# A change to a kernel

A Trainium2 kernel in Tile for eight cores. Each change is traced through the code before it is run; then its result is given, and at the end why.

## The inputs

From the reference program:

~~~python
D_MODEL = 1024
BATCH = 1
SEQ = 512
DEPTH = 1
EPS = 1e-6
ROPE_THETA = 10000.0
NEG_INF = -1e30
SWA_HEADS = 8
SWA_KV_HEADS = 2
SWA_GROUP = SWA_HEADS // SWA_KV_HEADS
SWA_HEAD_DIM = 64
SWA_WINDOW = 128
SWA_BLOCK = 128
MLA_HEADS = 8
MLA_Q_RANK = 256
MLA_KV_RANK = 128
MLA_NOPE_DIM = 64
MLA_ROPE_DIM = 32
MLA_V_DIM = 64
MLA_QK_DIM = MLA_NOPE_DIM + MLA_ROPE_DIM
MLA_Q_BLOCK = 128
SWA_WIDTH = SWA_HEADS * SWA_HEAD_DIM
MLA_WIDTH = MLA_HEADS * MLA_V_DIM
MIX_WIDTH = SWA_WIDTH + MLA_WIDTH
IN_SIZES = (SWA_HEADS * SWA_HEAD_DIM,
            SWA_KV_HEADS * SWA_HEAD_DIM,
            SWA_KV_HEADS * SWA_HEAD_DIM,
            MLA_Q_RANK,
            MLA_KV_RANK,
            MLA_ROPE_DIM)
IN_WIDTH = int(sum(IN_SIZES))
IN_SPLITS = tuple(int(v) for v in np.cumsum(IN_SIZES)[:-1])
PEER_HEADS = 8
PEER_N_KEYS = 128
PEER_EXPERTS = PEER_N_KEYS * PEER_N_KEYS
PEER_QUERY_DIM = 256
PEER_HALF_DIM = PEER_QUERY_DIM // 2
PEER_TOPK = 16
PEER_TOKEN_BLOCK = 128
def setup_float32(seed: int = 0) -> dict:
    key = jax.random.key(0)
    ks = jax.random.split(key, 20)
    f32 = jnp.float32
    nrm = lambda k, shape, s: jax.random.normal(k, shape, f32) * s
    L, D = DEPTH, D_MODEL
    return {
        "x": nrm(ks[0], (BATCH, SEQ, D), 1.0),
        "c": nrm(ks[1], (BATCH, D), 1.0),
        "w_ada": nrm(ks[2], (L, D, N_MOD * D), D ** -0.5),
        "b_ada": nrm(ks[3], (L, N_MOD * D), 0.01),
        "w_in": nrm(ks[4], (L, D, IN_WIDTH), D ** -0.5),
        "swa_sink": nrm(ks[5], (L, SWA_HEADS), 0.5),
        "mla_q_norm": 1.0 + nrm(ks[6], (L, MLA_Q_RANK), 0.02),
        "w_mla_q_up": nrm(ks[7], (L, MLA_Q_RANK, MLA_HEADS * MLA_QK_DIM), MLA_Q_RANK ** -0.5),
        "mla_kv_norm": 1.0 + nrm(ks[8], (L, MLA_KV_RANK), 0.02),
        "w_mla_kv_up": nrm(ks[9], (L, MLA_KV_RANK, MLA_HEADS * (MLA_NOPE_DIM + MLA_V_DIM)), MLA_KV_RANK ** -0.5),
        "out_norm_swa": 1.0 + nrm(ks[10], (L, SWA_WIDTH), 0.02),
        "out_norm_mla": 1.0 + nrm(ks[11], (L, MLA_WIDTH), 0.02),
        "w_out": nrm(ks[12], (L, MIX_WIDTH, D), MIX_WIDTH ** -0.5),
        "w_peer_query": nrm(ks[13], (L, D, PEER_HEADS * PEER_QUERY_DIM), D ** -0.5),
        "peer_sub_keys": nrm(ks[14], (L, PEER_HEADS, 2, PEER_N_KEYS, PEER_HALF_DIM), PEER_HALF_DIM ** -0.5),
        "peer_expert_u": nrm(ks[15], (L, PEER_EXPERTS, D), D ** -0.5),
        "peer_expert_v": nrm(ks[16], (L, PEER_EXPERTS, D), PEER_HEADS ** -0.5),
        "final_norm": 1.0 + nrm(ks[17], (D,), 0.02),
    }
def setup_float32(seed=0):
    import zlib
    import numpy as np
    out = dict(_drawn_inputs(seed))
    spreads = {}
    factors = {'b_ada': 2.931,
     'swa_sink': 8.0,
     'mla_q_norm': 8.0,
     'mla_kv_norm': 4.85,
     'out_norm_swa': 68.386,
     'out_norm_mla': 72.682,
     'final_norm': 24.993,
     'w_peer_query': 4.53,
     'peer_sub_keys': 4.682,
     'peer_expert_u': 5.101,
     'peer_expert_v': 4.53}
    for name, (base, spread) in spreads.items():
        noise = np.random.default_rng([zlib.crc32(name.encode()), seed]).standard_normal(out[name].shape)
        drawn = base * np.exp(spread * noise) if base else spread * noise
        out[name] = __import__('jax').numpy.asarray(drawn.astype(out[name].dtype))
    for name, factor in factors.items():
        out[name] = (out[name] * factor).astype(out[name].dtype)
    return out
def setup_inputs():
    return {k: jnp.asarray(v).astype(jnp.bfloat16) for k, v in setup_float32(0).items()}
~~~

## The kernel

This version passes the check below. Parts that the changes do not touch are left out, as marked.

~~~python
import ml_dtypes
import numpy as np
import concourse.bass as bass
import concourse.tile as tile
from concourse import mybir
F32, F16, BF16, U32 = mybir.dt.float32, mybir.dt.float16, mybir.dt.bfloat16, mybir.dt.uint32
ACT = mybir.ActivationFunctionType
OP = mybir.AluOpType
AX = mybir.AxisListType
GROUPS = [list(range(8))]
EPS = 1e-6
def input_shard_spec():
    cores = ("core_a", "core_b", "hbm")
    return {
        "w_ada": (None, None, cores),
# ... lines 16 to 28 left out
def constants():
# ... lines 30 to 40 left out
    return dict(
# ... lines 42 to 44 left out
        f16=np.concatenate([np.eye(128), sel, np.tile(np.arange(16), (128, 1)), rot], 1).astype(np.float16),
    )
def kernel(tc, ins, outs):
    nc = tc.nc
    pid = nc.partition_id()
    out = outs[0]
    K = {k: nc.inline_tensor(v, name="table_" + k) for k, v in constants().items()}
    def exchange(dst, src, kind, pattern, stream=None):
        with tc.collective(replica_groups=GROUPS, shared_outs=[dst], sems=1, stream=stream) as cc:
            (recv,) = cc.sems
            inc = cc.remote_dma_broadcast_einops(dst, src, remote_sem=recv, **{kind: pattern})
            cc.wait_inc(recv, inc, acquire=[dst])
    def rstd(out_ap, sum_ap, n):
        p = out_ap.shape[0]
        nc.scalar.activation(out_ap, sum_ap, ACT.Ln, bias=epsc[0:p, :], scale=1.0 / n)
        nc.scalar.activation(out_ap, out_ap, ACT.Exp, scale=-0.5)
    with tc.sbuf_pool(name="const", bufs=1) as cp, tc.psum_pool(name="ps", bufs=6) as pp, tc.psum_pool(
        name="pt", bufs=2
    ) as ptp, tc.sbuf_pool(name="stage", bufs=8) as sp:
        uT = cp.tile([128, 8, 2048], BF16, name="uT")
        wq = cp.tile([128, 8, 256], BF16, name="wq")
        keysT = cp.tile([128, 2, 128], BF16, name="keysT")
        ident = cp.tile([128, 128], F32, name="ident")
        cb = cp.tile([128, 512], BF16, name="cb")
        cf = cp.tile([128, 288], F16, name="cf")
        onesb = cp.tile([128, 128], BF16, name="onesb")
        mod = cp.tile([128, 6, 8], F32, name="mod")
# ... lines 72 to 77 stand in the diff
        h2T = [cp.tile([128, 8, 32], F16, name=f"h2T{g}") for g in range(2)]
        modall = cp.tile([48, 128], F32, name="modall")
        latall = cp.tile([128, 8, 256], F16, name="latall")
        oalls = [cp.tile([128, 8, 32], F16, name=f"oall{g}") for g in range(2)]
        h2all = [cp.tile([128, 8, 256], F16, name=f"h2all{g}") for g in range(2)]
        recvs = [cp.tile([128, 3, 32], F16, name=f"recv{g}") for g in range(2)]
        grs = [cp.tile([128, 8, 16, 32], F16, name=f"gr{g}") for g in range(2)]
        prs = [cp.tile([128, 512], F16, name=f"pr{n}") for n in range(3)]
        actg = [cp.tile([128, 16, 8, 32], F16, name="actg0")]
        scores = [cp.tile([128, 4, 128], F32, name="scores")]
        ijgs = [cp.tile([128, 3, 2, 16], F16, name=f"ijg{g}") for g in range(2)]
        iotaC = cp.tile([128, 128, 16], F16, name="iotaC")
        yalls = [cp.tile([128, 1024], BF16, name=f"yall{n}") for n in range(2)]
        def after(tile_elem, event_elem):
# ... lines 92 to 98 stand in the diff
            crow = ep.tile([8, 128], BF16, name="crow")
            bada = ep.tile([6, 128], BF16, name="bada")
            xo = ep.tile([64, 1024], BF16, name="xo")
            wqup = ep.tile([128, 2, 128], BF16, name="wqup")
            wkv = ep.tile([128, 128], BF16, name="wkv")
            sink = ep.tile([128, 1], BF16, name="sink")
            w_out = ep.tile([128, 8, 1024], BF16, name="w_out")
            wa = [sp.tile([128, 2, 768], BF16, name="stage") for _ in range(4)]
            order = tc.manual_schedule(
                engines={
                    mybir.EngineType.PE,
                    mybir.EngineType.Activation,
                    mybir.EngineType.DVE,
                    mybir.EngineType.SP,
                    mybir.EngineType.Pool,
                }
# ... lines 115 to 146 stand in the diff
            crowf = ep.tile([8, 128], F32, name="rowf")
            nc.vector.tensor_copy(crowf[:], crow[:])
            ccol_p = pp.tile([128, 512], F32, name="ps")
            nc.tensor.transpose(ccol_p[:, 0:8], crowf[:], ident[0:8, 0:8])
            ccol = ep.tile([128, 8], F32, name="ccol")
            nc.vector.tensor_copy(ccol[:], ccol_p[:, 0:8])
            cact = ep.tile([128, 8], F16, name="cact")
            sg = ep.tile([128, 8], F32, name="sg")
            nc.scalar.activation(sg[:], ccol[:], ACT.Exp, scale=-1.0)
            nc.vector.tensor_scalar(sg[:], sg[:], 1.0, None, OP.add)
            nc.vector.reciprocal(sg[:], sg[:])
            nc.vector.tensor_tensor(cact[:], sg[:], ccol[:], OP.mult)
            mod_p = pp.tile([128, 512], F32, name="ps")
            for k in range(8):
                for m in range(6):
                    nc.tensor.matmul(
                        mod_p[:, m : m + 1],
                        lhsT=wa[k // 2][:, k % 2, 128 * m : 128 * m + 128],
                        rhs=cact[:, k : k + 1],
                        start=(k == 0 and m == 0),
                        stop=(k == 7),
                        skip_group_check=True,
                    )
            modc = ep.tile([128, 6], F32, name="modc")
            nc.vector.tensor_copy(modc[:], mod_p[:, 0:6])
            modr_p = pp.tile([128, 512], F32, name="ps")
            nc.tensor.transpose(modr_p[0:6, 0:128], modc[:], ident[:])
# ... lines 174 to 181 stand in the diff
            for i in range(7):
# ... lines 183 to 188 stand in the diff
            nc.sync.dma_start(out=sink[:], in_=ins["swa_sink"][0:1, :].to_broadcast([128, 1]))
            for t in range(4):
                nc.sync.dma_start(
                    out=xo[16 * t : 16 * t + 16, :], in_=ins["x"][0, bass.ds(pid * 16 + 128 * t, 16), :]
                )
            raws = []
            def load_u(q, event):
                raw = sp.tile([128, 2, 1024], BF16, name="stage")
                if event is not None:
                    after(raw[0:1, 0, 0:1], event)
                nc.sync.dma_start(
                    out=raw[:],
                    in_=ins["peer_expert_u"][0, 256 * q : 256 * q + 256, :].rearrange("(e p) d -> p e d", p=128),
                )
                raws.append(raw)
            load_u(0, None)
            ss = ep.tile([128, 4], F32, name="ss")
            rs = ep.tile([128, 4], F32, name="rs")
            hT = ep.tile([128, 8, 512], F16, name="x")
            def square(t):
                if t % 2 == 0:
                    nc.scalar.activation(xn[:, t, :], x[:, t, :], ACT.Square, accum_out=ss[:, t : t + 1])
                else:
                    nc.vector.scalar_tensor_tensor(
                        xn[:, t, :], x[:, t, :], 1.0, x[:, t, :], OP.mult, OP.mult, accum_out=ss[:, t : t + 1]
                    )
            def norm(t):
                rstd(rs[:, t : t + 1], ss[:, t : t + 1], 1024)
                nc.vector.tensor_scalar(xn[:, t, :], x[:, t, :], rs[:, t : t + 1], None, OP.mult)
            def turn_x(t):
                for k in range(8):
                    nc.tensor.transpose(
                        xt_p[k // 2][:, k % 2, 128 * t : 128 * t + 128], xn[:, t, 128 * k : 128 * k + 128], ident16
                    )
            cols_p = pp.tile([128, 512], F32, name="ps")
            nc.tensor.transpose(cols_p[:, 0:11], rowf[:], ident[0:11, 0:11])
# ... lines 225 to 254 stand in the diff
                        hT[:, k, :], xt_p[k // 2][:, k % 2, :], sc1[:, k : k + 1], mod[:, 0, k : k + 1], OP.mult, OP.add
                    )
                else:
                    nc.scalar.activation(
                        hT[:, k, :],
                        xt_p[k // 2][:, k % 2, :],
                        ACT.Identity,
# ... lines 262 to 270 stand in the diff
            kT, qT, kvn = (qks[:, a, :] for a in range(3))
            qTa, kTa = qks[0:64, 4, :], qks[0:64, 5, :]
            pq = pp.tile([128, 512], F32, name="ps")
# ... lines 274 to 288 stand in the diff
                        skip_group_check=True,
                    )
# ... lines 291 to 298 stand in the diff
            )
            kr = ep.tile([128, 4, 16], F16, name="kr")
            nc.vector.tensor_tensor(
                kr[64:128],
                lat_p[64:128, 3, :].rearrange("p (t f) -> p t f", t=4),
                ropet[64:128, 2, :].rearrange("p (t f) -> p t f", t=4)[:, :, bass.ds(pid * 16, 16)],
                OP.mult,
            )
# ... lines 307 to 320 stand in the diff
                lats[:, 1:3, :], latg[:, 1:3, :], latr[:, 1:2, :].to_broadcast([128, 2, 64]), OP.mult
            )
            exchange(latall[:], lats[:].rearrange("p a b -> p (a b)"), "repeat", "R p f -> S p R f", stream="lat")
            lat = latall[:].rearrange("p r (a t f) -> p a t r f", a=4, t=4)
            def load_keys():
                nc.sync.dma_start(out=wq[:], in_=ins["w_peer_query"][0].rearrange("(k p) n -> p k n", p=128))
                nc.sync.dma_start(out=keys[:], in_=ins["peer_sub_keys"][0, 0].rearrange("a n d -> n a d"))
            keys = ep.tile([128, 2, 128], BF16, name="keys")
            sent = lats[0:1, 2, 0:1]
            load_u(1, sent)
            load_u(2, None)
            def load_w_out(pieces):
                for q, ab in pieces:
                    nc.sync.dma_start(
                        out=w_out[64 * ab : 64 * ab + 64, 4 * q : 4 * q + 4, :],
                        in_=ins["w_out"][0, 512 * ab + 256 * q : 512 * ab + 256 * q + 256, :].rearrange(
# ... lines 337 to 344 stand in the diff
                if et is None:
                    return None
                p = ptp.tile([128, 8, 128], BF16, name="pt")
                for k in range(8):
                    nc.tensor.transpose(p[:, k, :], raws[et // 2][:, et % 2, 128 * k : 128 * k + 128], identb)
                return p, uT[:, :, 128 * et : 128 * et + 128]
            def fill_out(job, by="a"):
                if job is None:
                    return
                p, dst = job
                if by == "b":
                    nc.scalar.copy(dst[:, 0:4], p[:, 0:4])
                    nc.vector.tensor_copy(dst[:, 4:8], p[:, 4:8])
                elif by == "d":
                    nc.vector.tensor_copy(dst, p[:])
                else:
                    nc.scalar.copy(dst, p[:])
            def fillers(n, by="a"):
                for i in range(n):
# ... lines 364 to 370 stand in the diff
            nc.tensor.matmul(p[:], lhsT=rot16, rhs=qk[:], start=True, stop=True)
            rb = ep.tile([128, 512], F16, name="tmp", bufs=3)
# ... lines 373 to 390 stand in the diff
            nc.vector.tensor_scalar(sinkf[:, 1:2], sink[:], 8.0, None, OP.mult)
            scB = 96.0 ** -0.5
            vB = ep.tile([128, 4, 64], F16, name="vB")
            class Half:
                pass
            def begin(g):
                h = Half()
                h.g = g
                h.stat = ep.tile([128, 12, 2], F32, name="stat", bufs=2)
                h.PB = ep.tile([128, 2, 512], F16, name="PB", bufs=2)
# ... lines 401 to 403 left out
                h.oT = ep.tile([128, 8, 2, 16], F16, name="oT", bufs=2)
# ... lines 405 to 410 left out
            def scores_a(h):
                h.sA = []
                for i in range(2):
                    n = 2 * h.g + i
                    lo, w = h.spans[i]
                    p = pp.tile([128, 512], F32, name="ps")
# ... lines 417 to 425 left out
                    for m, (col, mk) in enumerate(masks):
# ... lines 427 to 429 left out
                            rhs=maskb[:, mk : mk + 128],
                            start=False,
                            stop=(m == len(masks) - 1),
                            skip_group_check=True,
                        )
                    h.sA.append(p)
            def max_a(h):
                for i in range(2):
                    m, nm = (h.stat[:, a, i : i + 1] for a in (4, 5))
# ... lines 439 to 452 stand in the diff
                for i in range(2):
                    w = h.spans[i][1]
                    nc.vector.tensor_scalar(
                        h.PA[:, i, 0:w], h.PA[:, i, 0:w], h.stat[:, 7, i : i + 1], None, OP.mult
                    )
            def turn_a(h):
                p = pp.tile([128, 2, 384], F16, name="ps")
                for i in range(2):
                    w = h.spans[i][1]
# ... lines 462 to 469 left out
            def out_a(h):
                oa = pp.tile([128, 512], F32, name="ps")
                for i in range(2):
                    lo, w = h.spans[i]
                    for j in range(w // 128):
                        nc.tensor.matmul(
                            oa[0:64, 128 * i : 128 * i + 128],
                            lhsT=vA[:, lo + j, :],
                            rhs=h.PAT[:, i, 128 * j : 128 * j + 128],
                            start=(j == 0),
                            stop=(j == w // 128 - 1),
                        )
                nc.scalar.copy(h.oT[0:64], tok(oa[0:64, 0:256]))
            def scores_b(h):
                h.sB = []
                for i in range(2):
                    t = 2 * h.g + i
                    p = pp.tile([128, 512], F32, name="ps")
# ... lines 488 to 491 left out
            def softmax_b(h):
                for i in range(2):
                    m, nm, z = (h.stat[:, a, i : i + 1] for a in range(3))
                    p = h.sB[i]
                    nc.vector.reduce_max(m, p[:], AX.X)
                    nc.vector.tensor_scalar(nm, m, -scB, None, OP.mult)
                    nc.scalar.activation(h.PB[:, i, :], p[:], ACT.Exp, bias=nm, scale=scB, accum_out=z)
            def scale_b(h):
                for i in range(2):
                    nc.vector.reciprocal(h.stat[:, 3, i : i + 1], h.stat[:, 2, i : i + 1])
                    nc.vector.tensor_scalar(h.PB[:, i, :], h.PB[:, i, :], h.stat[:, 3, i : i + 1], None, OP.mult)
            def turn_b(h):
                ps = [pp.tile([128, 2, 256], F16, name="ps") for _ in range(2)]
                for j2 in range(2):
                    for i in range(2):
                        for j in range(2):
                            c = 128 * (2 * j2 + j)
                            nc.tensor.transpose(
                                ps[j2][:, j, 128 * i : 128 * i + 128], h.PB[:, i, c : c + 128], ident16
                            )
                nc.scalar.copy(h.PBT[:, 0:2, :], ps[0][:])
                nc.vector.tensor_copy(h.PBT[:, 2:4, :], ps[1][:])
            def out_b(h):
                ob = pp.tile([128, 512], F32, name="ps")
# ... lines 516 to 519 left out
                nc.vector.tensor_copy(h.oT[64:128], tok(ob[64:128, 0:256]))
                exchange(
                    oalls[h.g][:], h.oT[:].rearrange("p s t f -> p s (t f)"), "rearrange", "R P S F -> S P R F",
                    stream="heads",
                )
            bc = lambda a: a.unsqueeze(2).to_broadcast([128, 8, 32])
            bm = lambda a: a.unsqueeze(1).to_broadcast([128, 8, 32])
            def mix(h, meanwhile=lambda: None):
                oall = oalls[h.g]
                og = ep.tile([128, 8, 32], F16, name="og", bufs=2)
                osq = ep.tile([128, 8, 32], BF16, name="osq", bufs=2)
                nc.scalar.activation(osq[:], oall[:], ACT.Square)
                meanwhile()
                nc.vector.tensor_tensor(og[:], oall[:], bc(gmix), OP.mult)
                p = pp.tile([128, 512], F32, name="ps")
                for r in range(8):
                    nc.tensor.matmul(p[:, 0:32], lhsT=halfb, rhs=osq[:, r, :], start=(r == 0), stop=(r == 7))
                mr = ep.tile([128, 32], F32, name="mr", bufs=2)
                rstd(mr[:], p[:, 0:32], 512)
                h.og, h.mr = og, mr
            def mix_end(h):
                h.mixT = ep.tile([128, 8, 32], F16, name="mixT", bufs=2)
                nc.vector.tensor_tensor(h.mixT[:], h.og[:], bm(h.mr[:]), OP.mult)
            def residual(h):
                xg = x2T[:, :, 32 * h.g : 32 * h.g + 32]
                xf = ep.tile([128, 8, 32], F32, name="xf")
                xp = pp.tile([128, 8, 32], F32, name="ps")
                for n in range(8):
                    for r in range(8):
                        nc.tensor.matmul(
                            xp[:, n, :],
                            lhsT=w_out[:, r, 128 * n : 128 * n + 128],
# ... lines 552 to 555 left out
                nc.vector.tensor_tensor(xf[:], xp[:], bc(mod[:, 2, :]), OP.mult)
                nc.vector.tensor_tensor(xg, xf[:], xoT[:, :, 32 * h.g : 32 * h.g + 32], OP.add)
            def second_norm(h, meanwhile=lambda: None):
                xg = x2T[:, :, 32 * h.g : 32 * h.g + 32]
                xsq = ep.tile([128, 8, 32], BF16, name="xsq", bufs=2)
                nc.scalar.activation(xsq[:], xg, ACT.Square)
                x2s = ep.tile([128, 8, 32], F32, name="x2s")
                nc.vector.tensor_tensor(x2s[:], xg, bc(sc2[:]), OP.mult)
                p = pp.tile([128, 512], F32, name="ps")
                for n in range(8):
                    nc.tensor.matmul(p[:, 0:32], lhsT=onesb[:], rhs=xsq[:, n, :], start=(n == 0), stop=(n == 7))
                r2 = ep.tile([128, 32], F32, name="r2", bufs=2)
                rstd(r2[:], p[:, 0:32], 1024)
                meanwhile()
                nc.vector.tensor_tensor(x2s[:], x2s[:], bm(r2[:]), OP.mult)
                nc.vector.tensor_tensor(h2T[h.g][:], x2s[:], bc(mod[:, 3, :]), OP.add)
                exchange(
                    h2all[h.g][:],
                    h2T[h.g][:].rearrange("p a b -> p (a b)"),
                    "repeat",
                    "R p f -> S p R f",
                    stream="h2",
                )
# ... lines 579 to 585 left out
            def queries_mm(g):
                held[g] = [pp.tile([128, 512], F32, name="ps") for _ in range(2)]
# ... lines 588 to 596 left out
            def queries_a(g, pool):
                qh = pool.tile([128, 2, 256], F16, **spare(pool, "qh"))
                for a in range(2):
                    nc.scalar.copy(
# ... lines 601 to 604 left out
            def queries_b(g):
                qh = held[g]
                p = pp.tile([128, 4, 128], F32, name="ps")
# ... lines 608 to 616 left out
                nc.scalar.copy(scores[g][:], p[:])
# ... lines 618 to 632 left out
            def find(g, pool):
# ... lines 634 to 642 left out
                nc.vector.tensor_tensor(
                    cand[:],
                    vals[:, 0:2, :].unsqueeze(3).to_broadcast([128, 2, 16, 16]),
                    vals[:, 2:4, :].unsqueeze(2).to_broadcast([128, 2, 16, 16]),
# ... lines 647 to 661 left out
                nc.vector.tensor_tensor(e[:], best[:], best[:, :, 0:1].to_broadcast([128, 2, 16]), OP.subtract)
                nc.scalar.activation(e[:], e[:], ACT.Tanh, scale=0.5)
                pq = pool.tile([128, 4, 16], U32, name="pq")
                nc.vector.tensor_scalar(pq[:, 0:2, :], pos[:], 4, None, OP.logical_shift_right)
                nc.vector.tensor_scalar(pq[:, 2:4, :], pos[:], 15, None, OP.bitwise_and)
                pqf = pool.tile([128, 4, 16], F16, name="pqf")
                nc.vector.tensor_copy(pqf[:], pq[:])
                yield
                eq = pool.tile([128, 4, 16, 16], F16, **spare(pool, "eq"))
                wide = lambda a: a.to_broadcast([128, 4, 16, 16])
# ... lines 672 to 677 left out
                nc.vector.tensor_scalar(em[:], e[:], -1.0, 1.0, OP.mult, OP.add)
                nc.vector.tensor_tensor(eq[:], eq[:], wide(idxf[:].unsqueeze(2)), OP.mult)
# ... lines 680 to 686 left out
                nc.vector.scalar_tensor_tensor(e[:], e[:], 1.0, em[:], OP.add, OP.mult)
                nc.vector.tensor_reduce(z[:, :, 0], e[:], AX.X, OP.add)
                nc.vector.reciprocal(z[:], z[:])
                nc.vector.tensor_tensor(ijg[:, 2], e[:], z[:].to_broadcast([128, 2, 16]), OP.mult)
# ... lines 691 to 696 left out
            def act_mm(g, j, meanwhile=lambda: None):
                p = pp.tile([128, 2, 256], F32, name="ps")
# ... lines 699 to 712 left out
                nc.scalar.activation(
                    actg[g][:, 2 * j : 2 * j + 2].rearrange("p i a b -> p (i a b)"),
                    parts.pop((g, j))[:].rearrange("p a b -> p (a b)"),
                    ACT.Gelu,
                )
            def act(g, j):
                act_mm(g, j)
                act_gelu(g, j)
            h0, h1 = begin(0), begin(1)
            t4 = lambda a: a.rearrange("p (t r f) -> p t r f", t=4, r=8)
# ... lines 723 to 728 stand in the diff
            nc.vector.tensor_tensor(qT, p[:], ropet[:, 2, :], OP.mult)
            nc.scalar.copy(kT[0:64, :], pk[0:64, :])
# ... lines 731 to 777 stand in the diff
            out_b(h1)
            p = ptp.tile([128, 4, 128], BF16, name="pt")
            for a in range(2):
                nc.tensor.transpose(p[:, a, :], keys[:, a, :], identb)
            nc.scalar.copy(keysT[:], p[:, 0:2, :])
            fillers(2, "b")
            queries_mm(0)
            mix(h1, lambda: queries_a(0, ep))
            act_mm(0, 0, lambda: queries_b(0))
            mix_end(h1)
            residual(h1)
            act_mm(0, 1)
            found = find(0, ep)
            step(found, 2)
            second_norm(h1, lambda: step(found, 6))
            v = []
            for q in range(8):
                v.append(sp.tile([128, 2, 1024], BF16, name="stage"))
                if q == 0:
                    after(v[0][0:1, 0, 0:1], h2T[1][0:1, 0, 0:1])
                nc.sync.dma_start(
# ... lines 799 to 805 stand in the diff
            fillers(1)
            scores.append(cp.tile([128, 4, 128], F32, name="scores"))
            act(0, 3)
            queries_mm(1)
            queries_a(1, ep)
            step(found, 24)
            fillers(1)
            act(0, 4)
            queries_b(1)
            step(found)
        with tc.sbuf_pool(name="late", bufs=1, reuse_waits="tile") as lp:
            fn_b = lp.tile([16, 1024], BF16, name="fn_b")
            nc.sync.dma_start(out=fn_b[:], in_=ins["final_norm"][:].unsqueeze(0).to_broadcast([16, 1024]))
            def send_slots(g):
                p = pp.tile([128, 3, 2, 128], F16, name="ps")
# ... lines 821 to 824 left out
                for a in range(3):
                    nc.scalar.copy(
# ... lines 827 to 836 left out
            def onehots(g):
                recv, pairs = recvs[g], []
                for t in range(2):
                    A = lp.tile([128, 128, 16], F16, name="A", bufs=2)
                    B = lp.tile([128, 128, 16], F16, name="B", bufs=2)
                    col = lambda a: recv[:, a, 16 * t : 16 * t + 16].unsqueeze(1).to_broadcast([128, 128, 16])
                    nc.vector.tensor_tensor(A[:], iotaC[:], col(0), OP.is_equal)
                    (nc.gpsimd if t > g else nc.vector).tensor_tensor(A[:], A[:], col(2), OP.mult)
# ... lines 845 to 847 left out
            def gates(g, pairs):
                gs = lp.tile([128, 128, 32], F16, name="gs")
                for t, (A, B) in enumerate(pairs):
                    for c4 in range(4):
# ... lines 852 to 855 left out
                        c0 = 16 * t + 4 * c4
                        nc.scalar.copy(gs[:, :, c0 : c0 + 4].rearrange("p i c -> p c i"), p[:])
# ... lines 858 to 870 left out
            for b in range(2):
                p = ptp.tile([128, 512], F32, name="pt")
                for a in range(4):
                    nc.tensor.matmul(
                        p[:, 128 * a : 128 * a + 128],
                        lhsT=gf16[:, 4 * b + a : 4 * b + a + 1].to_broadcast([128, 128]),
# ... lines 877 to 880 left out
                nc.scalar.copy(gf[:, 512 * b : 512 * b + 512], p[:])
            fillers(1)
# ... lines 883 to 885 left out
            fillers(1)
# ... lines 887 to 901 left out
            def weigh(ct):
                g, h = ct // 2, ct % 2
                W = lp.tile([128, 16, 8, 16], F16, name="W", bufs=2)
                for ih in range(2):
                    sl = slice(8 * ih, 8 * ih + 8)
                    nc.vector.tensor_tensor(
# ... lines 908 to 910 left out
                        OP.mult,
# ... lines 912 to 915 left out
            def values(ct, lo, n, meanwhile=lambda: None):
                sl = slice(lo, lo + n)
                pa = pp.tile([128, 512], F32, name="ps")
# ... lines 919 to 930 left out
                nc.vector.tensor_tensor(po[:, 0:n], pa[:, 0:n], gf[:, sl], OP.mult)
                exchange(pr, po[:, 0:n], "rearrange", "R (S p) f -> S (R p) f", stream="sum")
                prs_[ct, lo] = pr
            def total(ct, part, lo, n, last=False):
                sl = slice(lo, lo + n)
# ... lines 936 to 952 left out
                else:
                    nc.vector.tensor_tensor(ys_[ct][:, sl], ys[0:16, 0:n], fn_b[:, sl], OP.mult)
            def finish(ct, parts, lo):
# ... lines 956 to 963 left out
                nc.scalar.activation(yo[:, 0:lo], y[:, 0:lo], ACT.Copy, scale=fs[:, 4:5])
                nc.vector.scalar_tensor_tensor(
                    yo[:, lo:1024], raw_[ct][0:16, 0 : 1024 - lo], fs[:, 4:5], fn_b[:, lo:1024], OP.mult, OP.mult
# ... lines 967 to 1009 left out
~~~

## The check

Each version is built for the chip and then run in the instruction-level simulator with its race detector on. The run must end, and the outputs must be finite and agree with the reference within bounds. A version can fail by a data race, a semaphore race, a deadlock, NaN or inf, wrong values, a read of memory that it has not written, or a refusal by the build. The simulator fills memory that was never written with NaN and refuses most reads of bytes that still belong to an earlier tile. Tile gives a tile its slot at its first write; tiles of one tag take their slots in the order in which the code first writes them, while other ready work may be reordered; a deadlock over slots is found when the kernel is built. The race detector takes semaphore waits and drains, with what follows from them, as order. Queue order serves between TensorE's matmuls and transposes, except in the row-tile case below; on another engine it does not order a compute instruction's write after an earlier compute instruction's read, whatever the distance. It also counts as data races, when nothing orders them, two engines on one PSUM bank and 32-partition quadrant, reads included; two matmuls from different row tiles of one tiling mode into one bank and quadrant; and two Pool instructions in which different Q7 cores both read or both write the same 16 partitions, the cores being counted from each operand's start partition. A wait on an engine's compute instruction covers its earlier compute instructions. Most reads of SBUF or PSUM bytes last written under another tensor's name are refused, padding included.

## Change 1, to the kernel above

~~~diff
--- before.py
+++ after.py
@@ -72,6 +72,7 @@
         x2T = cp.tile([128, 8, 64], F16, name="x2T")
         gf16 = cp.tile([128, 8], F16, name="gf16")
         epsc = cp.tile([128, 1], F32, name="epsc")
+        meanb = cp.tile([128, 2], BF16, name="meanb")
         nc.vector.memset(epsc[:], EPS)
         identb, maskb, halfb = cb[:, 0:128], cb[:, 128:384], cb[:, 384:512]
         ident16, sel16, iota16, rot16 = cf[:, 0:128], cf[:, 128:144], cf[:, 144:160], cf[:, 160:288]
@@ -92,7 +93,8 @@
             nc.vector.tensor_copy(tile_elem, event_elem)
         with tc.sbuf_pool(name="early", bufs=1) as ep:
             x = ep.tile([128, 4, 1024], BF16, name="x")
-            wt = [ep.tile([128, 4, 896], BF16, name=f"wt{q}") for q in range(2)]
+            wl = ep.tile([128, 8, 448], BF16, name="wl")
+            wqkv = ep.tile([128, 8, 192], BF16, name="wqkv")
             xn = ep.tile([128, 4, 1024], F16, name="xn")
             ropet = ep.tile([128, 3, 512], F16, name="ropet")
             rows = ep.tile([11, 128], BF16, name="rows")
@@ -115,32 +117,33 @@
             )
             order.__enter__()
             w_in = ins["w_in"][0]
+            for q in range(4):
+                nc.sync.dma_start(
+                    out=wa[q][:],
+                    in_=ins["w_ada"][0, 256 * q : 256 * q + 256, :].rearrange("(k p) n -> p k n", p=128),
+                )
             nc.scalar.dma_start(out=crow[:], in_=ins["c"][0].rearrange("(a p) -> a p", p=128))
             nc.scalar.dma_start(out=ident[:], in_=K["f32"][:, :])
             nc.scalar.dma_start(out=bada[:], in_=ins["b_ada"][0].rearrange("(a p) -> a p", p=128))
+            nc.sync.dma_start(out=cf[:], in_=K["f16"][:, :])
+            for t in range(4):
+                nc.sync.dma_start(out=x[:, t, :], in_=ins["x"][0, 128 * t : 128 * t + 128, :])
             nc.scalar.dma_start(out=rows[0:8, 0:64], in_=ins["out_norm_swa"][0].rearrange("(a p) -> a p", p=64))
             nc.scalar.dma_start(out=rows[0:8, 64:128], in_=ins["out_norm_mla"][0].rearrange("(a p) -> a p", p=64))
             nc.scalar.dma_start(out=rows[8:9, :], in_=ins["mla_kv_norm"][0].rearrange("(a p) -> a p", p=128))
             nc.scalar.dma_start(out=rows[9:11, :], in_=ins["mla_q_norm"][0].rearrange("(a p) -> a p", p=128))
-            for q in range(4):
+            kvh = (pid // 4) * 64
+            def load_w_in(dst, c0, n, ks=slice(0, 8)):
                 nc.sync.dma_start(
-                    out=wa[q][:],
-                    in_=ins["w_ada"][0, 256 * q : 256 * q + 256, :].rearrange("(k p) n -> p k n", p=128),
-                )
-            nc.sync.dma_start(out=cf[:], in_=K["f16"][:, :])
-            for t in range(4):
-                nc.sync.dma_start(out=x[:, t, :], in_=ins["x"][0, 128 * t : 128 * t + 128, :])
-            def load_w_in(q):
-                nc.sync.dma_start(
-                    out=wt[q][:, :, 192:864],
-                    in_=w_in[512 * q : 512 * q + 512, 512:1184].rearrange("(k p) n -> p k n", p=128),
-                )
-                nc.sync.dma_start(
-                    out=wt[q][:, :, 0:64],
-                    in_=w_in[512 * q : 512 * q + 512, bass.ds(pid * 64, 64)].rearrange("(k p) n -> p k n", p=128),
+                    out=dst[:, ks],
+                    in_=w_in[128 * ks.start : 128 * ks.stop, bass.ds(c0, n)].rearrange("(k p) n -> p k n", p=128),
                 )
             nc.scalar.preload_act_table_set("natural_log_exp_and_others")
+            lats = ep.tile([128, 4, 64], F16, name="lats")
             nc.gpsimd.memset(onesb[:], 1.0)
+            nc.gpsimd.memset(lats[:], 0.0)
+            nc.gpsimd.memset(meanb[:, 0:1], 1.0 / 128)
+            nc.gpsimd.memset(meanb[:, 1:2], 1.0 / 256)
             nc.gpsimd.iota(
                 iotaC[:], [[1, 128], [0, 16]], base=0, channel_multiplier=0, allow_small_or_imprecise_dtypes=True
             )
@@ -174,8 +177,8 @@
             modr = ep.tile([6, 128], F32, name="modr")
             nc.vector.tensor_tensor(modr[:], modr_p[0:6, 0:128], bada[:], OP.add)
             for q in range(2):
-                after(wt[q][0:1, 0, 192:193], modr[0:1, 0:1])
-                load_w_in(q)
+                after(wl[0:1, 4 * q, 0:1], modr[0:1, 0:1])
+                load_w_in(wl[:, :, 0:416], 768, 416, slice(4 * q, 4 * q + 4))
             rowf = ep.tile([11, 128], F32, name="rowf")
             nc.vector.tensor_copy(rowf[:], rows[:])
             warm_p = pp.tile([128, 512], F32, name="ps")
@@ -183,6 +186,9 @@
                 nc.tensor.matmul(warm_p[:], lhsT=wa[0][:, 0, 0:128], rhs=wa[i % 4][:, 1, 0:512], start=True, stop=True)
             exchange(modall[:], modr[:], "repeat", "R p f -> S (R p) f")
             nc.sync.dma_start(out=ropet[:], in_=K["rope"][:, :].rearrange("p (a b) -> p a b", a=3))
+            load_w_in(wqkv[:, :, 0:64], pid * 64, 64)
+            load_w_in(wqkv[:, :, 64:128], kvh + 512, 64)
+            load_w_in(wqkv[:, :, 128:192], kvh + 640, 64)
             nc.sync.dma_start(out=cb[:], in_=K["b16"][:, :])
             nc.sync.dma_start(out=wqup[:, :, 0:96], in_=ins["w_mla_q_up"][0].rearrange("(k p) n -> p k n", p=128))
             nc.sync.dma_start(out=wkv[:], in_=ins["w_mla_kv_up"][0])
@@ -225,30 +231,26 @@
             square(0)
             square(1)
             norm(0)
+            square(2)
+            square(3)
+            norm(1)
             cols = ep.tile([128, 11], F32, name="cols")
             nc.vector.tensor_copy(cols[:], cols_p[:, 0:11])
             gmix, gl = cols[:, 0:8], cols[:, 8:11]
-            square(2)
-            square(3)
-            norm(1)
-            norm(2)
             modt_p = pp.tile([128, 512], F32, name="ps")
             nc.tensor.transpose(modt_p[:, 0:48], modall[:], ident[0:48, 0:48])
+            norm(2)
             nc.vector.tensor_copy(mod[:].rearrange("p a b -> p (a b)"), modt_p[:, 0:48])
+            norm(3)
             sc1 = ep.tile([128, 8], F32, name="sc1")
             nc.vector.tensor_scalar(sc1[:], mod[:, 1, :], 1.0, None, OP.add)
             sc2 = ep.tile([128, 8], F32, name="sc2")
             nc.vector.tensor_scalar(sc2[:], mod[:, 4, :], 1.0, None, OP.add)
-            norm(3)
             xt_p = [pp.tile([128, 2, 512], F16, name="ps") for _ in range(4)]
             for t in range(4):
                 turn_x(t)
-            kvh = (pid // 4) * 64
-            def head_columns(w):
-                nc.gpsimd.tensor_scalar(w[:, :, 864:880], w[:, :, 848:864], -1.0, None, OP.mult)
-                nc.gpsimd.tensor_copy(w[:, :, 880:896], w[:, :, 832:848])
-                nc.vector.tensor_copy(w[:, :, 64:128], w[:, :, bass.ds(kvh + 192, 64)])
-                nc.vector.tensor_copy(w[:, :, 128:192], w[:, :, bass.ds(kvh + 320, 64)])
+            nc.gpsimd.tensor_scalar(wl[:, :, 416:432], wl[:, :, 400:416], -1.0, None, OP.mult)
+            nc.gpsimd.tensor_copy(wl[:, :, 432:448], wl[:, :, 384:400])
             for k in (0, 2, 1, 3, 6, 4, 7, 5):
                 if k in (0, 1, 4, 5, 6):
                     nc.vector.tensor_scalar(
@@ -262,9 +264,6 @@
                         bias=mod[:, 0, k : k + 1],
                         scale=sc1[:, k : k + 1],
                     )
-                if k == 0:
-                    head_columns(wt[0])
-            head_columns(wt[1])
             nc.gpsimd.tensor_scalar(wqup[:, :, 96:112], wqup[:, :, 80:96], -1.0, None, OP.mult)
             nc.gpsimd.tensor_copy(wqup[:, :, 112:128], wqup[:, :, 64:80])
             qks = ep.tile([128, 6, 512], F16, name="xn")
@@ -274,15 +273,15 @@
             def proj_qk(ks):
                 for k in ks:
                     nc.tensor.matmul(
-                        pq[:], lhsT=wt[k // 4][:, k % 4, 0:128], rhs=hT[:, k, :], start=(k == 0), stop=(k == 7)
+                        pq[:], lhsT=wqkv[:, k, 0:128], rhs=hT[:, k, :], start=(k == 0), stop=(k == 7)
                     )
             lat_p = pp.tile([128, 4, 64], F32, name="ps")
             own = hT[:].rearrange("p k (t f) -> p k t f", t=4)[:, :, :, bass.ds(pid * 16, 16)]
             for n, k in enumerate((0, 1, 2, 3, 6, 4, 7, 5)):
-                for a, c0 in enumerate((704, 448, 576, 768)):
+                for a, c0 in enumerate((256, 0, 128, 320)):
                     nc.tensor.matmul(
                         lat_p[:, a, :].rearrange("p (t f) -> p t f", t=4),
-                        lhsT=wt[k // 4][:, k % 4, c0 : c0 + 128],
+                        lhsT=wl[:, k, c0 : c0 + 128],
                         rhs=own[:, k],
                         start=(n == 0 and a == 0),
                         stop=(n == 7),
@@ -291,8 +290,6 @@
             latsq = ep.tile([128, 3, 64], BF16, name="latsq")
             latg = ep.tile([128, 3, 64], F16, name="latg")
             latr = ep.tile([128, 2, 64], F32, name="rowf")
-            lats = ep.tile([128, 4, 64], F16, name="lats")
-            nc.gpsimd.memset(lats[:], 0.0)
             nc.scalar.activation(latsq[:], lat_p[:, 0:3, :], ACT.Square)
             nc.vector.tensor_tensor(
                 latg[:], lat_p[:, 0:3, :], gl.unsqueeze(2).to_broadcast([128, 3, 64]), OP.mult
@@ -307,14 +304,19 @@
             nc.vector.tensor_tensor(
                 lats[64:96, 3, :].rearrange("p (t f) -> p t f", t=4), kr[64:96], kr[96:128], OP.add
             )
-            proj_qk(range(3))
+            proj_qk(range(2))
             pl = pp.tile([128, 2, 64], F32, name="ps")
-            nc.tensor.matmul(pl[:, 0, :], lhsT=onesb[:], rhs=latsq[:, 0, :], start=True, stop=True)
+            nc.tensor.matmul(pl[:, 0, :], lhsT=meanb[:, 0:1].to_broadcast([128, 128]), rhs=latsq[:, 0, :], start=True, stop=True)
             for a in (1, 2):
-                nc.tensor.matmul(pl[:, 1, :], lhsT=onesb[:], rhs=latsq[:, a, :], start=(a == 1), stop=(a == 2))
-            proj_qk(range(3, 8))
-            for a, n in ((0, 128), (1, 256)):
-                nc.scalar.activation(latr[:, a, :], pl[:, a, :], ACT.Ln, bias=epsc[:], scale=1.0 / n)
+                nc.tensor.matmul(
+                    pl[:, 1, :],
+                    lhsT=meanb[:, 1:2].to_broadcast([128, 128]),
+                    rhs=latsq[:, a, :],
+                    start=(a == 1),
+                    stop=(a == 2),
+                )
+            proj_qk(range(2, 8))
+            nc.scalar.activation(latr[:], pl[:], ACT.Ln, bias=epsc[:])
             nc.scalar.activation(latr[:], latr[:], ACT.Exp, scale=-0.5)
             nc.vector.tensor_tensor(lats[:, 0, :], latg[:, 0, :], latr[:, 0, :], OP.mult)
             nc.vector.tensor_tensor(
@@ -337,8 +339,7 @@
                             "(r d) n -> d r n", d=64
                         ),
                     )
-            load_w_out(((0, 0), (0, 1), (1, 0)))
-            load_u(3, None)
+            load_w_out(((0, 0), (0, 1), (1, 0), (1, 1)))
             fill = iter(range(16))
             def fill_pe():
                 et = next(fill, None)
@@ -364,7 +365,17 @@
                     fill_out(fill_pe(), by[i % len(by)])
             qk = ep.tile([128, 512], F16, name="tmp", bufs=3)
             nc.scalar.copy(qk[:], pq[:])
-            fillers(1)
+            vA = ep.tile([128, 4, 64], F16, name="vA")
+            pv = pp.tile([128, 512], F32, name="ps")
+            for t in range(4):
+                for k in range(8):
+                    nc.tensor.matmul(
+                        pv[:, 64 * t : 64 * t + 64],
+                        lhsT=hT[:, k, 128 * t : 128 * t + 128],
+                        rhs=wqkv[:, k, 128:192],
+                        start=(k == 0),
+                        stop=(k == 7),
+                    )
             ra = ep.tile([128, 512], F16, name="tmp", bufs=3)
             nc.vector.tensor_tensor(ra[:], qk[:], ropet[:, 0, :], OP.mult)
             p = pp.tile([128, 512], F32, name="ps")
@@ -373,18 +384,8 @@
             nc.vector.tensor_tensor(rb[:], p[:], ropet[:, 1, :], OP.mult)
             nc.vector.tensor_tensor(qTa, ra[0:64, :], rb[0:64, :], OP.add)
             nc.vector.tensor_tensor(kTa, ra[64:128, :], rb[64:128, :], OP.add)
-            vA = ep.tile([128, 4, 64], F16, name="vA")
-            p = pp.tile([128, 512], F32, name="ps")
-            for t in range(4):
-                for k in range(8):
-                    nc.tensor.matmul(
-                        p[:, 64 * t : 64 * t + 64],
-                        lhsT=hT[:, k, 128 * t : 128 * t + 128],
-                        rhs=wt[k // 4][:, k % 4, 128:192],
-                        start=(k == 0),
-                        stop=(k == 7),
-                    )
-            nc.scalar.copy(vA[:], p[:, 0:256].rearrange("p (a b) -> p a b", a=4))
+            fillers(1)
+            nc.scalar.copy(vA[:], pv[:, 0:256].rearrange("p (a b) -> p a b", a=4))
             nc.scalar.copy(gf16[:], mod[:, 5, :])
             sinkf = ep.tile([128, 2], F32, name="sinkf")
             nc.vector.tensor_copy(sinkf[:, 0:1], sink[:])
@@ -439,14 +440,16 @@
                     nc.vector.reduce_max(m, h.sA[i][:, 0 : h.spans[i][1]], AX.X)
                     nc.vector.tensor_scalar(nm, m, sinkf[:, 1:2], -0.125, OP.max, OP.mult)
             def exp_a(h, i):
-                nm, z, rz, es = (h.stat[:, a, i : i + 1] for a in range(5, 9))
+                nm, z = (h.stat[:, a, i : i + 1] for a in range(5, 7))
                 w = h.spans[i][1]
                 nc.scalar.activation(h.PA[:, i, 0:w], h.sA[i][:, 0:w], ACT.Exp, bias=nm, scale=0.125, accum_out=z)
-                nc.scalar.activation(es, sinkf[:, 0:1], ACT.Exp, bias=nm)
+            def exp_sink(h):
+                nc.scalar.activation(h.stat[:, 8, :], h.stat[:, 5, :], ACT.Exp, bias=sinkf[:, 0:1])
             def softmax_a(h):
                 max_a(h)
                 for i in range(2):
                     exp_a(h, i)
+                exp_sink(h)
             def scale_a(h):
                 nc.vector.tensor_tensor(h.stat[:, 6, :], h.stat[:, 6, :], h.stat[:, 8, :], OP.add)
                 nc.vector.reciprocal(h.stat[:, 7, :], h.stat[:, 6, :])
@@ -723,6 +726,7 @@
             p = pp.tile([128, 512], F32, name="ps")
             for a in range(2):
                 nc.tensor.matmul(t4(p[:]), lhsT=wqup[:, a, :], rhs=lat[:, 1 + a], start=(a == 0), stop=(a == 1))
+            nc.scalar.copy(t4(kvn), lat[:, 0])
             pk = pp.tile([128, 512], F32, name="ps")
             nc.tensor.matmul(t4(pk[0:64, :]), lhsT=wkv[:, 0:64], rhs=lat[:, 0], start=True, stop=True)
             scores_a(h0)
@@ -731,47 +735,48 @@
             nc.vector.tensor_tensor(qT[64:96, :], qT[64:96, :], qT[96:128, :], OP.add)
             nc.gpsimd.tensor_copy(t4(kT[64:96, :]), lat[64:96, 3])
             max_a(h0)
-            exp_a(h0, 0)
-            exp_a(h0, 1)
-            nc.scalar.copy(t4(kvn), lat[:, 0])
             scores_b(h0)
             p = pp.tile([128, 512], F32, name="ps")
             for t in range(4):
                 nc.tensor.matmul(
                     p[:, 64 * t : 64 * t + 64], lhsT=kvn[:, 128 * t : 128 * t + 128], rhs=wkv[:, 64:128], start=True, stop=True
                 )
+            exp_a(h0, 0)
+            exp_a(h0, 1)
+            softmax_b(h0)
+            exp_sink(h0)
             nc.scalar.copy(vB[:], p[:, 0:256].rearrange("p (a b) -> p a b", a=4))
-            softmax_b(h0)
-            fillers(1)
+            job = fill_pe()
             xoT = ep.tile([128, 8, 64], BF16, name="xo")
             xo_p = ptp.tile([128, 8, 64], BF16, name="pt")
             for k in range(8):
                 nc.tensor.transpose(xo_p[:, k, :], xo[:, 128 * k : 128 * k + 128], identb[0:64, 0:64])
+            fill_out(job)
             scale_a(h0)
             scale_b(h0)
             turn_a(h0)
             turn_b(h0)
+            out_a(h0)
             nc.scalar.copy(xoT[:], xo_p[:])
-            out_a(h0)
             out_b(h0)
-            sent = h0.oT[64:65, 0, 0, 0:1]
-            after(w_out[64:65, 4, 0:1], sent)
-            load_w_out(((1, 1),))
+            load_u(3, h0.oT[64:65, 0, 0, 0:1])
             load_keys()
-            for q in range(4, 8):
-                load_u(q, None)
-            fillers(4, "dada")
-            job = fill_pe()
+            load_u(4, None)
+            fillers(2, "da")
             scores_a(h1)
             scores_b(h1)
-            mix(h0, lambda: fill_out(job))
+            mix(h0)
             softmax_a(h1)
             mix_end(h0)
             softmax_b(h1)
+            fillers(1, "d")
             residual(h0)
             scale_a(h1)
-            second_norm(h0, lambda: scale_b(h1))
-            fillers(2)
+            second_norm(h0)
+            for q in range(5, 8):
+                load_u(q, h2T[0][0:1, 0, 0:1])
+            scale_b(h1)
+            fillers(3)
             turn_a(h1)
             turn_b(h1)
             out_a(h1)
@@ -799,7 +804,7 @@
                     out=v[q][:],
                     in_=ins["peer_expert_v"][0, 256 * q : 256 * q + 256, :].rearrange("(e p) d -> p e d", p=128),
                 )
-            fillers(1)
+            fillers(2)
             act_gelu(0, 0)
             act_gelu(0, 1)
             act(0, 2)
~~~

### Trace

1. The diff, in order.
   - `meanb` [128,2] BF16 is added to `cp`.
   - `wt[0..1]` become `wl` [128,8,448] and `wqkv` [128,8,192].
   - Initial DMAs are reordered, `load_w_in` gets a new form, and the `lats` memset moves early on Pool.
   - `wl` is loaded in two halves gated on `modr`; three `wqkv` loads follow `ropet`.
   - Norms and `cols` are reordered; `head_columns` goes, and two Pool operations on `wl` replace it.
   - `proj_qk`, the `lat_p` columns, the `pl` weights and a single `Ln` change.
   - All four `w_out` pieces load at once; `load_u(3)` moves later.
   - The V projection moves earlier into `pv`; `exp_sink` is split out.
   - The h0/h1 sequence, fillers and `load_u` order change.

2. Do the new weight columns match the old ones? `load_w_in(wl[:, :, 0:416], 768, 416, ...)` puts q latents at 0:256, kv at 256:384 and rope at 384:416. `IN_SIZES` sum to 1184, so 768+416 ends exactly there. The old `wt` column 192 held w_in column 512, so old 448 is w_in 768 and every old index drops by 448: 704, 448, 576, 768 become 256, 0, 128, 320, as written. The rotated columns 864:880 and 880:896 become 416:432 and 432:448, with sources 400:416 and 384:400. The columns agree.

3. Is all of `wl` written before the read? Trip q=0 covers rows 0:4 and q=1 rows 4:8, columns 0:416; Pool fills 416:448 for all eight. The last slice, 320:448, is therefore complete. `after(wl[0:1, 4 * q, 0:1], ...)` writes inside the half that its DMA then overwrites, and Tile orders the two writes. The two Pool instructions touch disjoint columns from partition 0, so each Q7 core keeps its own 16 partitions.

4. `wqkv`: the loads take `pid * 64`, `kvh + 512` and `kvh + 640`, 64 columns each. For pid 7, kvh is 64, so the starts are 448, 576 and 704, and the last end is 768. Old `kvh + 192` and `kvh + 320` minus 192 plus 512 give the same columns. The default `slice(0, 8)` covers 1024 rows. `kvh` is now defined before its use in DMA addresses, all in DRAM. Columns 0:192 are fully written.

5. Does the mean by `meanb` hold? 1/128 and 1/256 are exact powers of two in BF16. `meanb[:, 0:1].to_broadcast([128, 128])` is a stationary operand with a zero column step, the form that the kernel gives `gf16`, and both columns are memset. `pl[:, 0]` then holds sum/128 and `pl[:, 1]` sum/256, so `Ln` with no scale over [128,2,64] equals the old pair. The second `first_mm` in that bank clears bits only, not data, as the Trainium skill's PSUM page states, and the group in `pl[:, 0]` is already finished. Closed by `stop=True`.

6. `lats` is memset from partition 0 early; DVE writes planes 0 to 2 and `lats[64:96, 3, :]` afterwards, and the rest of plane 3 stays zero. It has a tag of its own, so nothing evicts it before `exchange(latall[:], ...)`. `latr` keeps tag "rowf", whose earlier holder is last read by the `cols_p` transpose.

7. Can the raws list be indexed too early? Fillers by `et`: one after `kTa` (0), `job` (1), `fillers(2, "da")` (2,3), "d" (4), `fillers(3)` (5,6,7), "b" (8,9), `fillers(2)` (10,11), then 12, 13 and, late, 14, 15. That is sixteen, as before. Before et 2 the list has raws 0 to 4; before et 5 all eight. The uT consumers `act_mm(0, 0)`, `(0, 1)`, `act(0, 2)`, `(0, 3)`, `(0, 4)` need et up to 1, 3, 5, 7, 9, all earlier in the code. From et 11 on the positions equal the old ones.

8. Do "stage" slots lock? Eight slots: `wa` takes four and raws 0 to 3 the rest; raws 4 to 7 need `wa` freed by the modulation and warm matmuls, long past. v[0] needs raw 0 (et 1), and v[7] raw 7 (et 15, on PE and ACT), which needs nothing queued behind v. `load_u(3, h0.oT[64:65, 0, 0, 0:1])` copies [1,1] F16 from partition 64 to partition 0, a single-input DVE copy; `oT[64:128]` was written in `out_b(h0)`. The gates from `h2T[0]` sit after `second_norm(h0)`, which needs, through `residual(h0)`, `w_out`, now loaded earlier. No cycle appears.

9. Do six "ps" slots suffice? The four `xt_p` plus `lat_p` and `pq` make six; `pl` waits for an `xt_p` release, and all hT writes precede the last lat matmuls. Then `pq` is freed by the `qk` copy, `pv` lives until `vA`, and the rotation tile is short. In h0, two sA tiles and two sB tiles stay live with the vB tile: five, because the q tile and `pk` are released by the writes of `qT` and `kT` that `scores_b(h0)` needs. In h1, sA, sB and the tile of `mix` make five. For "pt", `job` and `xo_p` are two; `fill_out(job)` frees the first and `xoT` the second, before the next filler. Enough.

10. Is the sink term the same? `exp_sink` computes exp(stat5 + sink), where the old line gave exp(sink + nm). `max_a` writes both columns of stat 5, and stat 8 is written before `scale_a` in both halves: `exp_sink(h0)` precedes `scale_a(h0)`, and `softmax_a(h1)` calls it. In `exp_a`, `range(5, 7)` yields nm and z. Same value.

11. The early V projection: `pv` runs t = 0 to 3, each group closed before the next `start`; hT and `wqkv` are complete. The rhs columns 128:192 are the v head. `kvn` is copied before `scores_b`, after the latent exchange, into a plane of `qks` that no other line shown writes. Norm and square order leaves each `ss` column written before its `norm(t)`, and the `x` slot passes to hT after `norm(3)`.

12. Space falls: `wt` took 14336 bytes per partition; `wl` plus `wqkv` take 10240, and `meanb` adds one small tile.

13. The riskiest new access is the stage gating with `load_u(3)` to `load_u(7)` moved behind h0; the sixteen-filler count and the `wa` releases close it. The column mapping and the mean weights come out equal. The left-out lines shared by both versions are not judged. The forecast is a pass.

Verdict before the run: it passes the check (chance of passing: 85 in 100).

### Result

The version passed the check.

## Why change 1 passed

A near version read memory that it had not written, or went out of bounds:

~~~text
concourse.bass_interp.WorkerFailure: Worker process crashed during simulation: 1 (exit code 1), 2 (exit code 1), 3 (exit code 1), 4 (exit code 1), 5 (exit code 1), 6 (exit code 1), 7 (exit code 1), 8 (exit code 1)
Worker 1 raised RuntimeError: Attempt to read data for sbuf tensor uT_113 (id: 6) accessed memory that's uninitialized
(The other workers' errors are in this exception's `raised`, and on stderr.)
~~~

From that version to this one:

~~~diff
--- before.py
+++ after.py
@@ -777,5 +777,5 @@
                 load_u(q, h2T[0][0:1, 0, 0:1])
             scale_b(h1)
-            fillers(2)
+            fillers(3)
             turn_a(h1)
             turn_b(h1)
@@ -805,5 +805,5 @@
                     in_=ins["peer_expert_v"][0, 256 * q : 256 * q + 256, :].rearrange("(e p) d -> p e d", p=128),
                 )
-            fillers(1)
+            fillers(2)
             act_gelu(0, 0)
             act_gelu(0, 1)
~~~

The change could most easily have broken at `uT`. Each filler transposes one 128-expert block, and `fill_out` writes it to `uT[:, :, 128 * et : 128 * et + 128]`. `uT` holds 2048 columns, so `fill = iter(range(16))` must be used up before the last columns are read.

The passing version's calls add up to sixteen: one after `kTa`, `job`, `fillers(2, "da")`, `fillers(1, "d")`, `fillers(3)`, `fillers(2, "b")`, `fillers(2)`, then two calls of `fillers(1)` in the early pool and two in the late pool.

The near version has `fillers(2)` and `fillers(1)` where this one has `fillers(3)` and `fillers(2)`. Its calls add up to fourteen. Blocks 14 and 15, columns 1792 to 2047, are never written, and nothing refuses a short count while the kernel is built, because `fill_pe` simply takes the next number. The message names `uT_113` as uninitialized, which fits. Which of the readers hit it first is not printed; likely the activation matmuls over the last columns.

The rule comes from the check and the message: most reads of SBUF bytes that were never written are refused, a matmul's read of `uT` among them.

On a chip. No chip run of this version is shown, and a pass in the simulator leaves that open.

The trace in hindsight. The forecast was right. Step 7 decided it: its list, 0, 1, 2 to 3, 4, 5 to 7, 8 to 9, 10 to 11, 12, 13, 14, 15, recounts to sixteen, and the near run shows what a count of fourteen does.

Step 9's "In h1, sA, sB and the tile of `mix` make five" is a true count, but it stops at `mix`. It leaves out the `xp` tile of `residual(h0)` and the tile of `second_norm(h0)`, which the code writes after `softmax_a(h1)` and `softmax_b(h1)`, the last readers shown of the score tiles; the pass settles that the six slots suffice.

Step 13 overstates one move: `load_u(4)` to `load_u(7)` already stood after `out_b(h0)` before the change. Only `load_u(3)` is new there, and `load_u(5)` to `load_u(7)` move on to after `second_norm(h0)`.

Step 7's claim that the matmuls need et up to 1, 3, 5, 7 and 9 rests on left-out lines of `act_mm`. Step 10's reading of `max_a` does not: its body is printed, in part in the kernel and in part as context in the diff.

To carry over. When a change moves calls that draw from one shared iterator to fill a buffer, add up all the calls and compare the total with the blocks that the buffer's readers need.
